# A change to a kernel

A Trainium2 kernel in raw Bass. Each change is traced through the code before it is run; then its result is given, and at the end why.

## The inputs

From the reference program:

~~~python
D_MODEL = 1024
BATCH = 1
SEQ = 512
DEPTH = 1
CHUNK = 64
EPS = 1e-6
A_HEADS = 8
A_HEAD_DIM = 64
A_WIDTH = A_HEADS * A_HEAD_DIM
A_LEFT_CHUNKS = 8
A_MAX_REL = 128
B_HEADS = 8
B_KEY_DIM = 64
B_VAL_DIM = 64
B_KWIDTH = B_HEADS * B_KEY_DIM
B_VWIDTH = B_HEADS * B_VAL_DIM
C_HEADS = 8
C_Q_RANK = 256
C_KV_RANK = 128
C_NOPE = 64
C_ROPE = 32
C_V = 64
C_WIDTH = C_HEADS * C_V
C_QBLOCK = 128
ROPE_BASE = 10000.0
N_BRANCH = 3
BRANCH_WIDTH = 512
D_FF = 4 * D_MODEL
IN_SPLIT_SIZES = (A_WIDTH, A_WIDTH, A_WIDTH,
                  B_KWIDTH, B_KWIDTH, B_VWIDTH, B_VWIDTH,
                  C_Q_RANK, C_KV_RANK, C_ROPE,
                  N_BRANCH * D_MODEL)
IN_COLS = sum(IN_SPLIT_SIZES)
DEPTH_2 = 2
Q_BLOCK = 128
N_MIXERS = 2
SB_HEADS = 16
SB_HEAD_DIM = D_MODEL // SB_HEADS
DIFF_HEADS = 8
DIFF_HEAD_DIM = D_MODEL // (2 * DIFF_HEADS)
DIFF_V_DIM = 2 * DIFF_HEAD_DIM
ROPE_THETA = 500000.0
ROT_DIM = DIFF_HEAD_DIM // 4
D_FF_2 = -(-8 * D_MODEL // (3 * 256)) * 256
def setup_inputs(seed=0):
    out = dict(first_inputs(seed))
    for name, value in second_inputs(seed + 1).items():
        if name != "x":
            out[name + "_2"] = value
    return out
def setup_inputs(seed=0):
    import zlib
    import numpy as np
    out = dict(_drawn_inputs(seed))
    spreads = {}
    factors = {'rel_bias': 3.809,
     'mla_q_norm_g': 8.0,
     'mla_kv_norm_g': 7.627,
     'attn_norm_2': 3.023,
     'q_norm_2': 8.0,
     'k_norm_2': 8.0,
     'lambda_q1_2': 4.648,
     'lambda_k1_2': 3.596,
     'lambda_q2_2': 3.644,
     'lambda_k2_2': 8.0,
     'sub_norm_2': 28.834,
     'ffn_norm_2': 3.21}
    for name, (base, spread) in spreads.items():
        noise = np.random.default_rng([zlib.crc32(name.encode()), seed]).standard_normal(out[name].shape)
        drawn = base * np.exp(spread * noise) if base else spread * noise
        out[name] = __import__('jax').numpy.asarray(drawn.astype(out[name].dtype))
    for name, factor in factors.items():
        out[name] = (out[name] * factor).astype(out[name].dtype)
    return out
~~~

## The kernel

This version passes the check below. Parts that the changes do not touch are left out, as marked.

~~~python
from contextlib import ExitStack
import numpy as np
import concourse.bass as bass
from concourse import mybir
ALU = mybir.AluOpType
ACT = mybir.ActivationFunctionType
F32 = mybir.dt.float32
F32R = mybir.dt.float32r
U32 = mybir.dt.uint32
I32 = mybir.dt.int32
AX = mybir.AxisListType.X
P = 128
# ... lines 13 to 19 left out
CX = {"eps": 0, "one": 1, "invA": 2, "invB": 18}
# ... lines 21 to 24 left out
def const_array():
# ... lines 26 to 48 left out
    c[:, CX["one"]] = 1.0
# ... lines 50 to 85 left out
def interleave(main, side, ratio):
    owed, m, s = 0.0, True, True
    while m or s:
        if m:
            t = next(main, None)
            m = t is not None
            if m:
                yield t
        owed += ratio
        while s and (owed >= 1 or not m):
            owed -= 1
            t = next(side, None)
            s = t is not None
            if s:
                yield t
# ... lines 101 to 103 left out
        self.src, self.ev, self.arg = src, ev, arg
# ... lines 105 to 124 left out
        self.e, self.w, self.t, self.o = lag
    def m(self, i, j=0):
        return self.map0 + self.maps * i + j + 1
    def i(self, i):
        return self.item0 + i + 1
    def turned(self, i):
        return ("at_pa" if i % 2 == 0 else "at_pd"), (self.item0 + i) // 2 + 1
    def head(self, h):
        return self.head0 + h + 1
    def tile(self, y):
        return self.tile0 + y + 1
LATE, SOON = (1, 2, 4, 5), (0, 1, 2, 3)
ATTN = {
    "A": Attn("A", 8, 1, 0, 0, 0, 0, 64, (4, 5, 0), (6, 1), (0, 1, 2, 3), None, "F7", LATE),
    "C0": Attn("C0", 4, 1, 32, 32, 8, 4, 64, (4, 5, 0), (6, 1), (4, 5, 6, 7), None, "F7", LATE),
    "C1": Attn("C1", 4, 1, 48, 48, 12, 6, 64, (4, 5, 0), (6, 1), (4, 5, 6, 7), None, "F7", LATE, 2),
    "D0": Attn("D0", 4, 2, 64, 64, 16, 8, 128, (4, 5), (6,), (0, 1, 2), (3, 4), "F8", SOON),
    "D1": Attn("D1", 4, 2, 80, 96, 20, 12, 128, (4, 5, 0, 1), (6,), (0, 1, 2, 3), (4, 5), "F8", LATE),
}
C_HEADS = (("F1", "F3"), ("F4", "F0"))
SB_X, SB_O = ((4, 5), (0, 6)), (1, 7)
GAIN_OF = ("mix", "ffn", "both", "ffn0", "attn1", "ffn1")
H_OF_NORM = (0, 2, 3, 4, 5, 6)
NORM_OF_H = {e: v for v, e in enumerate(H_OF_NORM)}
COLUMN_OF = {0: 0, 2: 1, 4: 2}
def root_ready(e):
    v = NORM_OF_H[e]
    return ("fin_t", 3) if v == 2 else ("n_r", 2 * v + 2)
class Plan:
    def __init__(self):
        self.steps, self.chunks, self.later, self.brought = [], [], [], set()
        self.banks, self.turn, self.ups = (0, 1, 2, 3), 0, []
        self.make()
        self.count()
    def add(self, *step):
        self.steps.append(step)
    def number(self, units):
        for u in units:
            for key in u.keys():
                u.chunks.append(len(self.chunks))
                self.chunks.append(key)
        return units
    def split(self, n):
        if n in self.brought:
            return []
        self.brought.add(n)
        return [("split", n)]
    def due(self, everything=False):
        for d in self.later:
            d[0] -= 1
        out = []
        while self.later and (everything or self.later[0][0] <= 0):
            out.append(self.later.pop(0)[1])
        return out
    def dense(self, units, more=None):
        n = 0
        for u in units:
            for _ in range(u.n):
                u.banks.append(self.banks[self.turn % len(self.banks)])
                self.turn += 1
            if u.kind == "rows":
                pieces = [(0, j * u.nk + k, j * u.nk + k + 2) for j in range(u.n) for k in range(0, u.nk, 2)]
            else:
                pieces = [(i, a, a + 2) for i in range(4) for a in range(0, 8, 2)]
            for piece in pieces:
                tick = [("mm", u, *piece)] + self.due() + (more or {}).get(n, [])
                n += 1
                if piece[1] == 0:
                    tick += self.split(u.chunks[piece[0]] + 1)
                if piece == pieces[-1]:
# ... lines 195 to 202 stand in the diff
                        self.later += [[1 + tt, ("dn", u, tt)] for tt in range(4)]
                        self.later += [[11 + h, ("dt", u, h)] for h in range(4)]
                yield tick
        rest = self.due(True)
        if rest:
            yield rest
    def run(self, ticks):
        for t in ticks:
            self.steps.extend(t)
    def attn(self, a):
        for n in range(a.nt + a.o + (4 if a.maps == 2 else 1)):
            yield [("at", a, n)]
    def sb(self, g):
        for s in range(19):
            yield [("sb", g, s)]
    def hgrn(self):
        for _ in range(6):
            yield []
        for p in range(4):
            yield [("h_turn", p)]
        for tt in range(4):
            yield [("h_decay", tt)]
        exps = [(p, lv) for p in range(4) for lv in range(1, 8)]
        ends = []
        yield [("h_zero",), ("h_exp", *exps.pop(0))]
        weigh = [(0, 1)]
        for p in range(4):
            for lv in range(8):
                tick = [("h_weigh", *w) for w in weigh]
                weigh = []
                if ends:
                    tick.append(ends.pop(0))
                if lv < 7:
                    tick.append(("h_score", p, lv))
                    if lv == 5:
                        tick.append(("h_state", p))
                else:
                    tick.append(("h_out", p))
                    ends += [(n, p) for n in ("h_sq", "h_ms", "h_fin", "h_low")]
                if exps and lv < 7:
                    tick.append(("h_exp", *exps.pop(0)))
                    if tick[-1][2] < 7:
                        weigh = [tick[-1][1:]]
                yield tick
        for e in ends:
            yield [e]
    def mla(self):
        def steps(g):
            return [[(n, g, i)] for n in ("c_q", "c_kv", "c_qt", "c_kt") for i in range(4)]
        yield []
        yield []
        for j in range(3):
            yield [("c_turn", j)]
        yield [("c_rope",)]
        yield from steps(0)
        second, a = steps(1), ATTN["C0"]
        for i, tick in enumerate(self.attn(a)):
            yield tick + (second.pop(0) if i >= a.nt else [])
        yield from second
        yield from self.attn(ATTN["C1"])
    def gate_up(self, n, y):
        out = []
        for m in range(0, 8, 2):
            gates = [rows(("w_in", 0), 0, 8, 4000 + n * 1024 + (m + j) * P, P, ("h", 0), "gate", at=n * 8 + m + j)
                     for j in range(2)]
            up = rows(("w_branch", n), 0, 4, m * P, 256, (y, 0), "up", n=n, m=m, gates=gates)
            self.ups += [(up, 0), (up, 1)]
            out += gates + [up]
        return out
    def out(self, w, k0, nk, src, norm=None, **arg):
        ncol = 1024 // nk
        return [rows(w, k0, nk, c0, ncol, src, "out", m=c0 // P, norm=norm, **arg) for c0 in range(0, D, ncol)]
    def make(self):
# ... lines 276 to 282 left out
        uF = [cols(win, 2560, 512, h0, "vcopy", to="F0"), cols(win, 2048, 512, h0, "bf")]
        uGA = self.gate_up(0, "yA")
# ... lines 285 to 289 left out
        tile, self.f_tile = 0, []
        for c in range(8):
            self.f_tile.append(tile)
            up = [rows(("w_ff1", 0), 0, 8, c * 512 + j * P, P, ("h", 2), "relu2", f=c, j=j, tile=tile + j) for j in range(4)]
            ff1.append((up, self.out(("w_ff2", 0), 4 * c, 4, ("f", c), norm=2 if c == 7 else None)))
            tile += 4
        for idx, ff, e, norm in ((0, ff2a, 4, 4), (1, ff2b, 6, None)):
            for c in range(6):
                up, k0, nj, f = [], max(4 * c - 2, 0), 4 if c else 2, 8 + 6 * idx + c
                self.f_tile.append(tile)
                for j in range(nj):
                    c0, wk = (k0 + j) * P, (k0 + j) % 8
                    gate = rows(("w_gate_2", idx), 0, 8, c0, P, ("h", e), "fgate", wk=wk)
                    up += [gate, rows(("w_up_2", idx), 0, 8, c0, P, ("h", e), "fup", gate=gate, wk=wk, f=f, j=j,
                                      tile=tile + j)]
                ff.append((up, self.out(("w_down_2", idx), k0, nj, ("f", f), norm=norm if c == 5 else None,
                                        ship=idx == 1 and c == 5)))
                tile += nj
        uq, uk, uv, ud = [], [], [], []
        for g in range(2):
            f = ("F0", "F2", "F3") if g == 0 else ("F4", "F6", "F8")
            uq.append([rows(win2a, 0, 8, g * 512 + j * P, P, ("h", 3), "qcopy", to=f[0], j=j) for j in range(4)])
            uk.append([rows(win2a, 0, 8, 1024 + g * 512 + j * P, P, ("h", 3), "kcopy", to=f[1], j=j) for j in range(4)])
            uv.append([cols(win2a, 2048 + g * 512, 512, ("h", 3), "vcopy", to=f[2])])
            s = (("F0", "F1", "F2"), ("F5", "F3"), "F4") if g == 0 else (("F0", "F5", "F6"), ("F7", "F0"), "F7")
            ud.append([cols(win2b, g * 512, 512, ("h", 5), "dq", raw=s[0][0], to=s[0][1:], gain="qn", at=2 * g),
                       cols(win2b, 1024 + g * 512, 512, ("h", 5), "dq", raw=s[1][0], to=s[1][1:], gain="kn", at=2 * g + 1),
                       cols(win2b, 2048 + g * 512, 512, ("h", 5), "vcopy", to=s[2])])
        uoS = [self.out(("w_out_2", 0), 4 * g, 4, (f"yS{g}", 0), norm=3 if g else None) for g in range(2)]
        uoD = [self.out(("w_out_2", 1), 4 * g, 4, (f"yD{g}", 0), norm=5 if g else None) for g in range(2)]
        self.uA, self.uB, self.uF, self.uGA, self.uC, self.uGB, self.uGC, self.uO = uA, uB, uF, uGA, uC, uGB, uGC, uO
        self.ff1, self.ff2a, self.ff2b, self.uq, self.uk, self.uv, self.ud = ff1, ff2a, ff2b, uq, uk, uv, ud
        self.uoS, self.uoD = uoS, uoD
        def chain(ff):
            out = list(ff[0][0])
            for c in range(1, len(ff)):
                out += ff[c][0] + ff[c - 1][1]
            return out + ff[-1][1]
        for q, g in zip(uB[0:4], uB[4:8]):
            g.arg["before"] = q
        self.tile_unit = [u for c in range(8) for u in ff1[c][0]]
        for ff in (ff2a, ff2b):
            ups = [u for up, _ in ff for u in up if u.ev == "fup"]
            gates = [u for up, _ in ff for u in up if u.ev == "fgate"]
            for gate, up in zip(gates[8:], ups):
                gate.arg["before"] = up
        stages = [uA, uB, uF, uGA, uC, uGB, uGC, uO, chain(ff1), uq[0] + uk[0] + uv[0], uq[1][:3] + uk[1][:3], uv[1],
                  uq[1][3:] + uk[1][3:] + uoS[0], uoS[1], chain(ff2a), ud[0], ud[1], uoD[0], uoD[1], chain(ff2b)]
        for units in stages:
            self.number(units)
        def roots(v, column=False):
            more = {2: [("stat", v), ("root", v)]}
            if v == 2:
                more[3] = [("root2",)]
                more.update({8 + m: [("xfin", m)] for m in range(8)})
            if column:
                more[5] = [("column", v)]
            return more
        self.add("begin")
        self.steps += self.split(0) + [("first", m) for m in range(6)]
        self.steps += self.split(1) + [("first", m) for m in (6, 7)]
        self.add("zero", "F0", "F1")
        self.run(self.dense(uA[:8], roots(0, True) | {6: [("late",)], 9: [("late2",)]}))
        self.banks = (0, 1, 6, 7)
        self.run(self.dense(uA[8:]))
        self.banks = (2, 3)
        self.run(interleave(self.dense(uB), self.attn(ATTN["A"]), 37 / 32))
        self.banks = (0, 1, 2, 3)
        self.run(self.dense(uF[:1]))
        self.banks = (4, 5, 6, 7)
# ... lines 360 to 366 stand in the diff
        self.banks = (2, 3)
        self.run(interleave(self.dense(uGB), self.mla(), 76 / 48))
        self.banks = (0, 1, 2, 3)
        self.run(self.dense(uGC, {10 + 8 * i: [("again", i)] for i in range(4)}))
        self.run(self.dense(uO))
        self.run(self.dense(chain(ff1), roots(1)))
        self.run(self.dense(uq[0] + uk[0], roots(2, True)))
        self.banks = (0, 1, 6, 7)
        self.run(self.dense(uv[0]))
        self.banks = (2, 3)
        first, second = list(self.sb(0)), list(self.sb(1))
        self.run(interleave(self.dense(uq[1][:3] + uk[1][:3]), iter(first[:17]), 17 / 24))
        self.banks = (0, 1, 2, 3)
        self.run(self.dense(uv[1], {1: first[17], 4: first[18], 14: second[0]}))
        self.banks = (2, 3)
        self.run(interleave(self.dense(uq[1][3:] + uk[1][3:] + uoS[0]), iter(second[1:]), 18 / 24))
        self.banks = (0, 1, 2, 3)
        self.run(self.dense(uoS[1]))
        self.run(self.dense(chain(ff2a), roots(3)))
        self.add("zero", "F1", "F2")
        self.banks = (0, 1, 2, 3, 4, 5)
        self.run(self.dense(ud[0], roots(4, True)))
        self.banks = (0, 1, 2, 3)
        self.add("zero", "F5", "F6")
        self.run(interleave(self.dense(ud[1]), self.attn(ATTN["D0"]), 19 / 48))
        self.banks = (2, 3)
        self.run(interleave(self.dense(uoD[0]), self.attn(ATTN["D1"]), 24 / 16))
        self.banks = (0, 1, 2, 3)
        self.run(self.dense(uoD[1]))
        self.run(self.dense(chain(ff2b), roots(5)))
        self.steps = [s for s in self.steps if s[0] != "split" or s[1] < len(self.chunks)]
    def count(self):
        mm = act = dve = sig = xp = scaled = 0
        self.chunk_done = [0] * len(self.chunks)
        self.x_added = {}
        for step in self.steps:
            if step[0] == "mm":
                _, u, i, a, b = step
                if u.kind == "rows" and b % u.nk == 0:
                    mm += 1
                    u.done[b // u.nk - 1] = self.chunk_done[u.chunks[0]] = mm
                if u.kind == "cols" and i < 3 and b == 8:
                    mm += 1
                    self.chunk_done[u.chunks[i]] = mm
                if u.kind == "cols" and i == 3 and a >= 4:
                    mm += 2
                    u.done[a - 4], u.done[a - 3] = mm - 1, mm
                    self.chunk_done[u.chunks[3]] = mm
            elif step[0] == "ev":
                u = step[1]
                for j in range(u.n):
                    if u.ev in ("qsplit", "bq", "bg", "gate", "fgate", "fup"):
                        scaled += 1
                        u.scaled[j] = scaled
                    if u.ev == "relu2":
                        act, dve = act + 1, dve + 1
                    elif u.ev in ("qsplit", "bq", "bg", "gate"):
                        act += 1
                    elif u.ev == "bf":
                        pass
                    elif u.ev in ("vcopy", "c", "dq"):
                        act, dve = act + j % 2, dve + 1 - j % 2
                    elif u.ev == "fgate":
                        act, dve = act + 1, dve + 1
                    else:
                        dve += 1
                    u.act[j], u.dve[j] = act, dve
                    if u.ev == "up" and u.arg["n"]:
                        xp += 1
                        self.x_added[u.arg["n"], u.arg["m"] + j] = xp
# ... lines 437 to 439 left out
            elif step[0] == "bf":
# ... lines 441 to 460 left out
SEMS = """pos gain con con2 x0 x1 x2 x3 bias xr0 xr1 xr2 xr3 cw out raw0 raw1
# ... lines 462 to 465 left out
    bf_z bf_m bf_e bf_l bf_k
# ... lines 467 to 473 left out
        self.e, self.S, self.seen = e, S, {}
    def wait_ge(self, name, n):
        if n > self.seen.get(name, 0):
            self.seen[name] = n
            self.e.wait_ge(self.S[name], n)
# ... lines 479 to 491 left out
        self.W = [sb(f"W{i}", T) for i in range(9)]
# ... lines 493 to 496 left out
        self.bank = [self.ps[:, i * T:(i + 1) * T] for i in range(8)]
# ... lines 498 to 598 left out
def tensor_program(pe, S, B, plan):
    at = Once(pe, S)
# ... lines 601 to 606 left out
    def transposes(bank, ins, rows=P):
# ... lines 608 to 657 left out
        bank, ones = empty(7), B.const("onesD")
# ... lines 659 to 678 left out
        bank = empty(6)
# ... lines 680 to 711 left out
        bank = empty(b)
# ... lines 713 to 744 left out
        bank = empty(6)
# ... lines 746 to 760 left out
        bank = empty(6)
# ... lines 762 to 765 left out
    def h_decay(tt):
        b = 4 + tt % 2
        bank = empty(b)
        at.wait_ge("con2", 16)
        at.wait_ge("bf_l", 4)
# ... lines 771 to 773 left out
        bank = empty(6)
# ... lines 775 to 779 left out
    def h_state(p):
        two = [empty(b) for b in h_pair(p, 7)]
        at.wait_ge("hg_dk", 4)
        for tt in range(4):
            at.wait_ge(*plan.freed(plan.uF[0], tt)[0])
# ... lines 785 to 810 left out
        bank = empty(7)
# ... lines 812 to 828 left out
        bank = empty(6)
# ... lines 830 to 833 left out
        bank = empty((6, 1)[j % 2])
# ... lines 835 to 841 left out
        bank = empty(b)
# ... lines 843 to 852 left out
        bank = empty(b)
# ... lines 854 to 862 left out
        bank = empty(b)
# ... lines 864 to 916 left out
        bank = empty(6)
# ... lines 918 to 929 left out
def scalar_program(act, S, B, plan, load_table):
    at = Once(act, S)
    one, eps = B.const("one", 1), B.const("eps", 1)
    def begin():
        load_table()
    def late():
# ... lines 936 to 942 left out
        act.activation(B.W[6][:, 130:132], B.W[6][:, 128:130], ACT.Exp).then_inc(S["su_a"], 1)
# ... lines 944 to 960 left out
    def root(v):
# ... lines 962 to 964 left out
        act.activation(to, B.bank[7][:], ACT.Ln, bias=eps, scale=1.0).then_inc(S["n_r"], 1)
        at.wait_ge("n_r", 2 * v + 1)
        act.activation(to, to, ACT.Exp, scale=-0.5).then_inc(S["n_r"], 1)
    def root2():
        t = B.fin_root(1)
        at.wait_ge("fin_t", 2)
        act.activation(t, t, ACT.Ln, bias=eps, scale=1.0).then_inc(S["fin_a"], 1)
        at.wait_ge("fin_a", 1)
        act.activation(t, t, ACT.Exp, scale=-0.5).then_inc(S["fin_a"], 1)
    def merge(m):
        if m >= 4:
            at.wait_ge("mm", plan.uGC[-1].end())
        at.wait_ge("x_add", 8 + m + 1)
        act.copy(B.tile(("merged", 1), m)[0], B.xt(m)).then_inc(S["h_hi"], 1)
    def ev(u):
        if u.ev in ("bq", "bg", "gate", "fgate"):
            return sigmoid(u)
        for j in range(u.n):
            bank = B.bank[u.banks[j]]
            if u.ev == "qsplit":
                js = slice(u.arg["j"] * T, (u.arg["j"] + 1) * T)
                at.wait_ge("ev_s", u.scaled[j])
                act.copy(B.F[u.arg["to"][0]][0:64, js], bank[0:64, :])
                act.copy(B.F[u.arg["to"][1]][64:128, js], bank[64:128, :]).then_inc(S["ev_a"], 1)
            elif u.ev in ("vcopy", "dq") and j % 2:
                to = u.arg["to"] if u.ev == "vcopy" else u.arg["raw"]
                at.wait_ge("n_c", COLUMN_OF[NORM_OF_H[u.src[1]]] + 1)
                at.wait_ge("mm", u.done[j])
                act.mul(B.F[to][:, j * T:(j + 1) * T], bank[:], B.column(u.src[1])[:, j:j + 1]).then_inc(S["ev_a"], 1)
            elif u.ev == "c" and j % 2:
                at.wait_ge("n_c", 1)
                at.wait_ge("mm", u.done[j])
                act.mul(B.F["F4"][:, j * 416:(j + 1) * 416], bank[:, 0:416], B.column(0)[:, j:j + 1]).then_inc(S["ev_a"], 1)
            elif u.ev == "relu2":
                n = u.arg["tile"]
                at.wait_ge("ev_d", u.dve[j])
                if n >= 4:
                    at.wait_ge("f_hi", n - 3)
                    at.wait_ge("f_lo", n - 3)
                act.activation(B.W[4 + n % 4][:], B.W[n % 4][:], ACT.Square).then_inc(S["ev_a"], 1)
                at.wait_ge("ev_a", u.act[j])
                high(u, 4 + n % 4)
            elif u.ev == "fup":
                at.wait_ge("ev_d", u.dve[0])
                high(u, u.arg["wk"])
            elif u.ev == "out" and u.arg["norm"] is not None:
                at.wait_ge("ev_d", u.dve[j])
                normed(u.arg["norm"], u.arg["m"] + j)
    def high(u, w):
        js = slice(u.arg["j"] * T, (u.arg["j"] + 1) * T)
        act.copy(B.pair(("f", u.arg["f"]))[0][:, js], B.W[w][:]).then_inc(S["f_hi"], 1)
    def sigmoid(u):
        bank = B.bank[u.banks[0]]
        if u.ev == "gate":
            w = B.W[u.arg["at"] % 4]
            bank = w
        else:
            w = B.W[u.arg["wk"]]
            if "before" in u.arg:
                at.wait_ge("ev_d", u.arg["before"].dve[0])
                if u.ev == "fgate":
                    at.wait_ge("f_lo", u.arg["before"].arg["tile"] + 1)
        at.wait_ge("ev_s", u.scaled[0])
        act.activation(w[:], bank[:], ACT.Exp, scale=-1.0).then_inc(S["ev_a"], 1)
        at.wait_ge("ev_a", u.act[0])
        act.activation(w[:], w[:], ACT.Ln, bias=one).then_inc(S["sig"], 1)
        at.wait_ge("sig", u.sig - 1)
        act.activation(w[:], w[:], ACT.Exp, scale=-1.0).then_inc(S["sig"], 1)
    def bf(u, i):
        k = B.f4("F1")
# ... lines 1035 to 1043 stand in the diff
                act.activation(k[:, n, :], k[:, n, :], ACT.Exp).then_inc(S["bf_k"], 1)
    def attn(a, n):
        if a.maps == 2 and (n - a.o - 1) % 4 == 3 and 0 <= n - a.o - 1 < a.nt:
            h = (n - a.o - 1) // 4
            v, w = a.tile(h) - 8, B.W[7 + h % 2]
            at.wait_ge("d_st", v)
            act.activation(w[:], B.bank[6][:], ACT.Ln, bias=eps, scale=1.0).then_inc(S["d_r"], 1)
            at.wait_ge("d_r", 2 * v - 1)
            act.activation(w[:], w[:], ACT.Exp, scale=-0.5).then_inc(S["d_r"], 1)
        if a.maps == 2 and (n - a.o - 2) % 4 == 3 and 0 <= n - a.o - 2 < a.nt:
            h = (n - a.o - 2) // 4
            at.wait_ge("d_y", a.tile(h) - 8)
            hi = B.R[0 if a.name == "D0" else 2]
            act.copy(hi[:, h * T:(h + 1) * T], B.W[7 + h % 2][:]).then_inc(S["at_yh"], 1)
        if (n - a.o) % 4 == 3 and 0 <= n - a.o < a.nt:
            h = (n - a.o) // 4
            if a.maps == 2:
                at.wait_ge("at_yl", a.tile(h) - 2)
                at.wait_ge("at_o", a.head(h))
                act.activation(B.W[7 + h % 2][:], B.bank[7][:], ACT.Square).then_inc(S["d_sq"], 1)
            elif h % 2:
                y = a.y0 + h // 2
                at.wait_ge("at_o", a.head(h))
                act.copy(B.R[0][:, y * T:(y + 1) * T], B.bank[7][:]).then_inc(S["at_yh"], 1)
        i = n - a.t
        if 0 <= i < a.nt and i % 2 == 0:
            turned(a, i)
        i = n - a.e
        if 0 <= i < a.nt:
            nk = (i % 4 + 1) * P
            for j in range(a.maps):
                slots = a.P1 if j == a.maps - 1 else a.P2
                p = B.W[slots[i % len(slots)]]
                st = B.stat(a.maps * i + j)
                if j == a.maps - 1 and i >= len(slots):
                    at.wait_ge("at_t", a.i(i - len(slots)))
                elif j < a.maps - 1 and i >= len(slots):
                    at.wait_ge("at_w", a.m(i - len(slots), 1))
                b = B.bank[a.X[(a.maps * i + j) % len(a.X)]]
                src = p if a.name == "A" else b
                at.wait_ge("at_m", a.m(i, j))
                act.activation(p[:, 0:nk], src[:, 0:nk], ACT.Exp, bias=st[:, 0:1],
                               accum_out=st[:, 1:2]).then_inc(S["at_e"], 1)
    def turned(a, i):
        h, qt = i // 4, i % 4
        if h:
            at.wait_ge("at_o", a.head(h - 1))
        at.wait_ge("at_t", a.i(i))
        dst = B.f4(a.PT)[:, 0:qt + 1, qt * P:(qt + 1) * P]
        src = B.bank[a.TB[i % len(a.TB)]][:, 0:(qt + 1) * P].rearrange("p (k t) -> p k t", k=qt + 1)
        act.copy(dst, src).then_inc(S["at_pa"], 1)
    def h_decay(tt):
        at.wait_ge("hg_ds", tt + 1)
        act.activation(B.V(tt), B.bank[4 + tt % 2][:], ACT.Exp).then_inc(S["hg_de"], 1)
    def h_exp(p, lv):
        n = 6 * p + lv - 1
        if lv < 7:
            at.wait_ge("hg_k", n - 3)
            at.wait_ge("hg_q", n - 3)
        else:
            at.wait_ge("hg_dk", 4)
            at.wait_ge("hg_o", p)
        at.wait_ge("hg_xs", 7 * p + lv)
        act.activation(B.h_decays(n) if lv < 7 else B.V(2), B.bank[6][:], ACT.Exp).then_inc(S["hg_xe"], 1)
    def h_sq(p):
        at.wait_ge("yb_l", p)
        at.wait_ge("hg_o", p + 1)
        act.activation(B.V(3), B.bank[7][:], ACT.Square).then_inc(S["hg_sq"], 1)
    def h_ms(p):
        w = B.V(3)
        at.wait_ge("hg_ms", p + 1)
        act.activation(w, B.bank[6][:], ACT.Ln, bias=eps, scale=1.0).then_inc(S["hg_r"], 1)
        at.wait_ge("hg_r", 2 * p + 1)
        act.activation(w, w, ACT.Exp, scale=-0.5).then_inc(S["hg_r"], 1)
# ... lines 1118 to 1120 left out
    def c_norm():
# ... lines 1122 to 1129 left out
        act.activation(s[:, :, 2:3], s[:, :, 0:1], ACT.Ln, bias=eps, scale=1.0 / 256).then_inc(S["c_n"], 1)
        act.activation(s[:, :, 3:4], s[:, :, 1:2], ACT.Ln, bias=eps, scale=1.0 / 128).then_inc(S["c_n"], 1)
        at.wait_ge("c_n", 10)
        act.activation(s[:, :, 2:4], s[:, :, 2:4], ACT.Exp, scale=-0.5).then_inc(S["c_n"], 1)
# ... lines 1134 to 1156 left out
    def sb(g, s):
        for hf in range(2):
            if s < 16:
# ... lines 1160 to 1162 left out
                act.activation(w[:, 0:n], w[:, 0:n], ACT.Exp).then_inc(S["sb_e"], 1)
                at.wait_ge("sb_e", 2 * i + 1)
                act.activation(w[:, 0:n], w[:, 0:n], ACT.Ln, bias=one).then_inc(S["sb_e"], 1)
            if hf == 0 and 1 <= s < 17:
                v, _, kt = sb_item(g, s - 1)
                n = T - kt * P
                for i in range(2):
                    at.wait_ge("sb_u", 2 * v + i + 1)
                    act.activation(B.sb_weights(v, i)[:, 0:n], B.bank[SB_X[v % 2][i]][:, 0:n],
                                   ACT.Exp).then_inc(S["sb_w"], 1)
# ... lines 1173 to 1177 left out
    def dn(u, tt):
# ... lines 1179 to 1184 left out
        act.activation(s[:, 0:8], s[:, 0:8], ACT.Ln, bias=eps, scale=1.0 / 64).then_inc(S["dn_r"], 1)
        at.wait_ge("dn_r", 2 * n + 1)
        act.activation(s[:, 0:8], s[:, 0:8], ACT.Exp, scale=-0.5).then_inc(S["dn_r"], 1)
# ... lines 1188 to 1195 left out
    todo = {"begin": begin, "late": late, "split": split, "first": first, "root": root, "root2": root2, "merge": merge, "at": attn,
            "ev": ev, "bf": bf,
# ... lines 1198 to 1202 left out
def vector_program(dve, S, B, plan):
    at = Once(dve, S)
# ... lines 1205 to 1269 left out
        normed_low(0, m)
        if m % 2:
            at.wait_ge("n_sq", m + 1)
            dve.tensor_tensor(B.W[m - 1][:], B.W[m - 1][:], B.W[m][:], ALU.add).then_inc(S["n_add"], 1)
    def normed_low(v, m):
        ms = slice(m * T, (m + 1) * T)
        at.wait_ge("h_hi", 8 * H_OF_NORM[v] + m + 1)
        dve.scalar_tensor_tensor(out=B.hl[:, ms], in0=B.xt(m), scalar=B.gain_of(v, m), in1=B.hh[:, ms].bitcast(F32),
                                 op0=ALU.mult, op1=ALU.subtract).then_inc(S["h_lo"], 1)
    def root(v):
        if v == 2:
            t = B.fin_root(1)
            at.wait_ge("n_r", 6)
            at.wait_ge("fin_st", 1)
            dve.tensor_tensor(t, B.bank[6][:], B.fin_root(0), ALU.mult).then_inc(S["fin_t"], 1)
            at.wait_ge("fin_t", 1)
            dve.tensor_tensor(t, t, B.fin_root(0), ALU.mult).then_inc(S["fin_t"], 1)
    def root2():
        at.wait_ge("fin_a", 2)
        dve.tensor_tensor(B.W[8][:], B.fin_root(0), B.fin_root(1), ALU.mult).then_inc(S["fin_t"], 1)
    def xfin(m):
        at.wait_ge("fin_sq", 8)
        dve.scalar_tensor_tensor(out=B.xt(m), in0=B.xt(m), scalar=B.gain("fin", m), in1=B.fin_root(0), op0=ALU.mult,
                                 op1=ALU.mult).then_inc(S["fin_x"], 1)
        x_done[m] = ("fin_x", m + 1)
    def column(v):
        at.wait_ge("n_ct", COLUMN_OF[v] + 1)
        dve.tensor_copy(B.column(H_OF_NORM[v]), B.bank[6][:, 0:4]).then_inc(S["n_c"], 1)
    def merge(m):
        hi, lo = B.tile(("merged", 1), m)
        at.wait_ge("h_hi", 8 + m + 1)
        low(lo, B.xt(m), hi, "h_lo")
    def scale(u, j, to):
        at.wait_ge(*root_ready(u.src[1]))
        at.wait_ge("mm", u.done[j])
        dve.tensor_tensor(to[:], B.bank[u.banks[j]][:], B.W[8][:], ALU.mult).then_inc(S["ev_s"], 1)
    def ev(u):
        if u.ev == "bf":
            return
        for j in range(u.n):
            bank = B.bank[u.banks[j]]
            if u.ev in ("qsplit", "bq", "bg"):
                scale(u, j, bank)
            elif u.ev == "qcopy":
                js = slice(u.arg["j"] * T, (u.arg["j"] + 1) * T)
                at.wait_ge(*root_ready(u.src[1]))
                at.wait_ge("ev_d", plan.x_at["out", 7])
                at.wait_ge("mm", u.done[j])
                dve.tensor_tensor(B.F[u.arg["to"]][:, js], bank[:], B.W[8][:], ALU.mult).then_inc(S["ev_d"], 1)
            elif u.ev == "kcopy":
                js = slice(u.arg["j"] * T, (u.arg["j"] + 1) * T)
                at.wait_ge(*root_ready(u.src[1]))
                at.wait_ge("mm", u.done[j])
                dve.scalar_tensor_tensor(out=B.F[u.arg["to"]][:, js], in0=bank[:], scalar=0.125, in1=B.W[8][:],
                                         op0=ALU.mult, op1=ALU.mult).then_inc(S["ev_d"], 1)
            elif u.ev in ("vcopy", "dq") and j % 2 == 0:
                to = u.arg["to"] if u.ev == "vcopy" else u.arg["raw"]
                at.wait_ge("n_c", COLUMN_OF[NORM_OF_H[u.src[1]]] + 1)
                at.wait_ge("mm", u.done[j])
                dve.tensor_scalar(B.F[to][:, j * T:(j + 1) * T], bank[:], B.column(u.src[1])[:, j:j + 1], None,
                                  ALU.mult).then_inc(S["ev_d"], 1)
            elif u.ev == "c" and j % 2 == 0:
                at.wait_ge("n_c", 1)
                at.wait_ge("mm", u.done[j])
                dve.tensor_scalar(B.F["F4"][:, j * 416:(j + 1) * 416], bank[:, 0:416], B.column(0)[:, j:j + 1], None,
                                  ALU.mult).then_inc(S["ev_d"], 1)
            elif u.ev == "gate":
                n = u.arg["at"]
                if n >= 4:
                    before, i = plan.ups[n - 4]
# ... lines 1340 to 1347 stand in the diff
                if n >= 4:
                    at.wait_ge("ev_a", plan.tile_unit[n - 4].act[0])
                at.wait_ge(*root_ready(u.src[1]))
                at.wait_ge("mm", u.done[j])
                dve.scalar_tensor_tensor(out=B.W[n % 4][:], in0=bank[:], scalar=0.0, in1=B.W[8][:], op0=ALU.max,
                                         op1=ALU.mult).then_inc(S["ev_d"], 1)
                tile_low(u, B.W[4 + n % 4])
            elif u.ev == "fgate":
                w = B.W[u.arg["wk"]]
                scale(u, j, bank)
                at.wait_ge("ev_s", u.scaled[j])
                at.wait_ge("sig", u.sig)
                dve.tensor_tensor(w[:], bank[:], w[:], ALU.mult).then_inc(S["ev_d"], 1)
            elif u.ev == "fup":
                w = B.W[u.arg["wk"]]
                scale(u, j, bank)
                at.wait_ge("ev_d", u.arg["gate"].dve[0])
                at.wait_ge("ev_s", u.scaled[j])
                dve.tensor_tensor(w[:], bank[:], w[:], ALU.mult).then_inc(S["ev_d"], 1)
                tile_low(u, w)
            elif u.ev == "up":
                ev_up(u, j, bank)
            elif u.ev == "out":
                ev_out(u, j, bank)
    def tile_low(u, w):
        hi, lo = B.pair(("f", u.arg["f"]))
        js = slice(u.arg["j"] * T, (u.arg["j"] + 1) * T)
        at.wait_ge("f_hi", u.arg["tile"] + 1)
        low(lo[:, js], w[:], hi[:, js], "f_lo")
    def ev_up(u, j, bank):
        m, gate = u.arg["m"] + j, u.arg["gates"][j]
        w = B.W[gate.arg["at"] % 4]
        to = w[:] if u.arg["n"] else B.xt(m)
        at.wait_ge("sig", gate.sig)
        at.wait_ge("mm", u.done[j])
        dve.tensor_tensor(to, bank[:], w[:], ALU.mult).then_inc(S["ev_d"], 1)
    def ev_out(u, j, bank):
        m, v = u.arg["m"] + j, u.arg["norm"]
        at.wait_ge("mm", u.done[j])
        if u.arg.get("add"):
            at.wait_ge(f"xr{m // 2}", 16)
            before = B.F[f"F{m // 4}"][:, (m % 4) * T:(m % 4 + 1) * T]
        else:
            at.wait_ge(*x_done[m])
            before = B.xt(m)
        dve.tensor_tensor(B.xt(m), bank[:], before, ALU.add).then_inc(S["ev_d"], 1)
        x_done[m] = ("ev_d", u.dve[j])
        if v is not None:
            normed_low(v, m)
    def ev2(u):
        bank, w = B.bank[u.banks[0]], B.W[u.arg["wk"]]
        js = slice(u.arg["j"] * T, (u.arg["j"] + 1) * T)
        at.wait_ge("sig", u.sig)
        if u.ev == "bg":
            dve.tensor_tensor(B.F["F6"][:, js], bank[:], w[:], ALU.mult).then_inc(S["ev_d"], 1)
        else:
            dve.tensor_tensor(B.F["F4"][:, js], bank[:], w[:], ALU.mult).then_inc(S["ev_d"], 1)
    def bf(u, i):
        lf, k = B.f4("F8"), B.f4("F1")
        if i < 2:
            at.wait_ge("n_c", 1)
            for n in (2 * i, 2 * i + 1):
                bank = B.bank[u.banks[n]]
# ... lines 1411 to 1422 stand in the diff
    def attn(a, n):
        if a.maps == 2:
            attn_norm(a, n)
        elif (n - a.o - 1) % 8 == 7 and 0 <= n - a.o - 1 < a.nt:
            h = (n - a.o - 1) // 4
            ys = slice((a.y0 + h // 2) * T, (a.y0 + h // 2 + 1) * T)
            at.wait_ge("at_yh", a.tile(h // 2))
            low(B.R[1][:, ys], B.bank[7][:], B.R[0][:, ys], "at_yl")
        i = n - a.t
        if 0 <= i < a.nt and i % 2:
            turned(a, i)
        i = n - a.e
        if 0 <= i < a.nt:
            for j in range(a.maps):
                masked(a, i, j)
        i = n - a.w
        if 0 <= i < a.nt:
            weights(a, i)
    def attn_norm(a, n):
        i = n - a.o - 3
        if i % 4 == 3 and 0 <= i < a.nt:
            h = i // 4
            hi, lo = (B.R[0], B.R[1]) if a.name == "D0" else (B.R[2], B.R[3])
            hs = slice(h * T, (h + 1) * T)
            at.wait_ge("at_yh", a.tile(h))
            low(lo[:, hs], B.W[7 + h % 2][:], hi[:, hs], "at_yl")
        i = n - a.o - 2
        if i % 4 == 3 and 0 <= i < a.nt:
            h = i // 4
            w = B.W[7 + h % 2]
            at.wait_ge("d_r", 2 * (a.tile(h) - 8))
            dve.scalar_tensor_tensor(out=w[:], in0=B.bank[7][:], scalar=B.misc_part("subg"), in1=w[:], op0=ALU.mult,
                                     op1=ALU.mult).then_inc(S["d_y"], 1)
    def turned(a, i):
        h, qt = i // 4, i % 4
        if h:
            at.wait_ge("at_o", a.head(h - 1))
        at.wait_ge("at_t", a.i(i))
        dst = B.f4(a.PT)[:, 0:qt + 1, qt * P:(qt + 1) * P]
        src = B.bank[a.TB[i % len(a.TB)]][:, 0:(qt + 1) * P].rearrange("p (k t) -> p k t", k=qt + 1)
        dve.tensor_copy(dst, src).then_inc(S["at_pd"], 1)
    def slot(a, i, j):
        slots = a.P1 if j == a.maps - 1 else a.P2
        return B.W[slots[i % len(slots)]]
    def masked(a, i, j):
        h, nk = i // 4, (i % 4 + 1) * P
        b, src = B.bank[a.X[(a.maps * i + j) % len(a.X)]], B.bank[a.X[(a.maps * i + j) % len(a.X)]]
        at.wait_ge("at_s", a.m(i, j))
        if a.name == "A":
            src, near = slot(a, i, j), min(nk, 256)
            bias = B.x[:, h * 256:(h + 1) * 256]
            at.wait_ge("bias", 16)
            if i >= len(a.P1):
                at.wait_ge("at_t", a.i(i - len(a.P1)))
            if nk > 256:
                dve.tensor_scalar(src[:, 0:nk - 256], b[:, 0:nk - 256], B.gain("far", h), None, ALU.add)
            dve.tensor_tensor(src[:, nk - near:nk], b[:, nk - near:nk], bias[:, 256 - near:256],
                              ALU.add).then_inc(S["at_b"], 1)
        else:
            dve.memset(b[0:64, nk - 64:nk], NEG).then_inc(S["at_b"], 1)
        at.wait_ge("at_b", a.m(i, j))
        dve.tensor_reduce(B.stat(a.maps * i + j)[:, 0:1], src[:, 0:nk], AX, ALU.max, negate=True).then_inc(S["at_m"], 1)
    def weights(a, i):
        nk = (i % 4 + 1) * P
        p, st = slot(a, i, a.maps - 1), B.stat(a.maps * i + a.maps - 1)
        if a.maps == 1:
            at.wait_ge("at_e", a.m(i))
            dve.reciprocal(st[:, 2:3], st[:, 1:2]).then_inc(S["at_r"], 1)
            at.wait_ge("at_r", a.m(i))
            dve.tensor_scalar(p[:, 0:nk], p[:, 0:nk], st[:, 2:3], None, ALU.mult).then_inc(S["at_w"], 1)
# ... lines 1493 to 1633 left out
    todo = {"late": late, "late2": late2, "split": split, "first": first, "root": root, "root2": root2, "xfin": xfin, "column": column,
            "merge": merge, "ev": ev, "ev2": ev2, "bf": bf, "at": attn, "h_turn": h_turn, "h_decay": h_decay, "h_weigh": h_weigh, "h_state": h_state,
# ... lines 1636 to 1640 left out
def gpsimd_program(pool, S, B, plan):
    at = Once(pool, S)
# ... lines 1643 to 1749 left out
    def sb(g, s):
        if 1 <= s < 17 and sb_item(g, s - 1)[2] in (1, 2):
            v, _, kt = sb_item(g, s - 1)
            for hf in range(2):
                both, later = B.sb_logs(kt, hf)[:, (kt + 1) * P:T], B.sb_logs(kt + 1, hf)[:, (kt + 1) * P:T]
                at.wait_ge("sb_u", 2 * v + hf + 1)
                alone()
                pool.tensor_tensor(both, both, later, ALU.add).then_inc(S["sb_sp"], 1)
# ... lines 1758 to 1788 left out
def sync_program(sp, S, B, plan, dram):
    at = Once(sp, S)
# ... lines 1791 to 1813 left out
    def late():
# ... lines 1815 to 1817 left out
        sp.dma_start(B.x[:, 0:2048], dram["bias"]).then_inc(S["bias"], 16)
# ... lines 1819 to 1847 left out
    S = {n: ctx.enter_context(nc.semaphore(n)) for n in SEMS}
    B = Memory(nc, ctx)
# ... lines 1850 to 1875 left out
def kernel(**inputs):
# ... lines 1877 to 1888 left out
    dram = {
# ... lines 1890 to 1893 left out
        "bias": given("in_bias", bias_layout(a["rel_bias"][0])),
# ... lines 1895 to 1902 left out
~~~

## The check

Each version is built for the chip and then run in the instruction-level simulator with its race detector on. The run must end, and the outputs must be finite and agree with the reference within bounds. A version can fail by a data race, a semaphore race, a deadlock, NaN or inf, wrong values, a read of memory that it has not written, or a refusal by the build. The simulator fills memory that was never written with NaN and refuses most reads of bytes that still belong to an earlier tile.

## Change 1, to the kernel above

~~~diff
--- before.py
+++ after.py
@@ -195,8 +195,6 @@
                     tick.append(("ev", u))
                     if u.ev == "up" and u.arg["n"] == 2:
                         self.later += [[2 if u.arg["m"] < 4 else 1000, ("merge", u.arg["m"] + j)] for j in range(2)]
-                    if u.ev == "bf":
-                        self.later += [[1 + i, ("bf", u, i)] for i in range(4)]
                     if u.ev in ("bq", "bg"):
                         self.later.append([1, ("ev2", u)])
                     if u.ev == "dq":
@@ -360,7 +358,7 @@
         self.run(self.dense(uF[1:]))
         self.banks = (0, 1)
         recurrence = list(self.hgrn())
-        self.run(interleave(self.dense(uGA), iter(recurrence[:-4]), 47 / 48))
+        self.run(interleave(self.dense(uGA, {i: [("bf", uF[1], i)] for i in range(4)}), iter(recurrence[:-4]), 47 / 48))
         self.banks = (0, 1, 4, 5)
         self.run(self.dense(uC, {2 + 2 * i: t for i, t in enumerate(recurrence[-4:])}))
         self.add("c_norm")
@@ -1035,9 +1033,9 @@
         if i < 2:
             for n in (2 * i, 2 * i + 1):
                 at.wait_ge("bf_m", n + 1)
-                act.activation(B.W[n][:], B.W[n][:], ACT.Exp).then_inc(S["bf_e"], 1)
+                act.activation(B.W[4 + n][:], B.W[4 + n][:], ACT.Exp).then_inc(S["bf_e"], 1)
                 at.wait_ge("bf_e", 2 * n + 1)
-                act.activation(B.W[n][:], B.W[n][:], ACT.Ln, bias=one).then_inc(S["bf_e"], 1)
+                act.activation(B.W[4 + n][:], B.W[4 + n][:], ACT.Ln, bias=one).then_inc(S["bf_e"], 1)
         else:
             for n in (2 * i - 4, 2 * i - 3):
                 at.wait_ge("ev_d", u.dve[n])
@@ -1340,8 +1338,6 @@
                     at.wait_ge("ev_d", before.dve[i])
                     if before.arg["n"]:
                         at.wait_ge("x_add", plan.x_added[before.arg["n"], before.arg["m"] + i])
-                else:
-                    at.wait_ge("bf_l", 4)
                 scale(u, j, B.W[n % 4])
             elif u.ev == "relu2":
                 n = u.arg["tile"]
@@ -1411,12 +1407,12 @@
                 at.wait_ge("mm", u.done[n])
                 dve.tensor_scalar(bank[:], bank[:], B.column(0)[:, n:n + 1], None, ALU.mult).then_inc(S["bf_z"], 1)
                 at.wait_ge("bf_z", n + 1)
-                dve.tensor_scalar(B.W[n][:], bank[:], -1.0, 30.0, ALU.mult, ALU.min).then_inc(S["bf_m"], 1)
+                dve.tensor_scalar(B.W[4 + n][:], bank[:], -1.0, 30.0, ALU.mult, ALU.min).then_inc(S["bf_m"], 1)
         else:
             for n in (2 * i - 4, 2 * i - 3):
                 bank = B.bank[u.banks[n]]
                 at.wait_ge("bf_e", 2 * n + 2)
-                dve.scalar_tensor_tensor(out=lf[:, n, :], in0=B.W[n][:], scalar=-1.0, in1=bank[:], op0=ALU.mult,
+                dve.scalar_tensor_tensor(out=lf[:, n, :], in0=B.W[4 + n][:], scalar=-1.0, in1=bank[:], op0=ALU.mult,
                                          op1=ALU.min).then_inc(S["bf_l"], 1)
                 at.wait_ge("bf_l", n + 1)
                 dve.tensor_tensor(k[:, n, :], lf[:, n, :], bank[:], ALU.subtract).then_inc(S["ev_d"], 1)
~~~

### Trace

1. The hunks, in order.
 - `dense`: the four `("bf", u, i)` entries are no longer put into `self.later` when unit `bf` is evacuated.
 - `make`: `dense(uGA, ...)` gets `{i: [("bf", uF[1], i)]}` for i = 0..3.
 - ACT `bf`: Exp and Ln work in place on `B.W[4 + n]` instead of `B.W[n]`; semaphores `bf_m` and `bf_e` are unchanged.
 - DVE `gate`: the `else` branch waiting for `bf_l` 4 is removed; it guarded W[0..3].
 - DVE `bf`: the min result is written to W[4+n] and later read from W[4+n]. Banks 4..7, F8, F1, `bf_z`, `bf_l` and `ev_d` are untouched.

2. Is the new step order what the dictionary intends? `uF` holds two units, so `uF[1:]` is the `bf` unit alone, with four banks out of (4,5,6,7). Previously the entries `[1 + i, ...]` were flushed by `rest = self.due(True)` at the end of that dense run. Now tick n of `uGA` is `[("mm", ...)] + self.due() + more.get(n)`, then `split`, then `ev`. A gate has nk = 8, which is 4 ticks with pieces of two. Tick 0 holds mm then bf 0; tick 1 bf 1; tick 2 bf 2; tick 3 mm, bf 3, and only then `("ev", gate 0)`. `uF` is a local name in `make`, and n starts at 0. The run has 4 × (4+4+4) = 48 ticks, so all four keys are met.

3. Does the recurrence overtake? `hgrn` opens with six empty ticks. With ratio 47/48, the first main tick leaves owed at 0.98 and yields no side tick, and after main tick 3 at most three empty side ticks are used. `h_turn` follows bf 3 on every queue, as before.

4. Counts: do `u.dve` values still match? `count` walks `self.steps`, and the engine programs take their waits from its numbers. No unit of `uGA` is evacuated before bf 3, because the first `ev` is later in tick 3. So the sequence of `ev_d` increments is the same as before: vcopy, bf 2 (n = 0, 1), bf 3 (n = 2, 3), then `uGA`. The body of the `bf` branch of `count` is left out.

5. Chain for n = 0. DVE waits `mm` at `u.done[0]`, scales the bank, increments `bf_z`, waits `bf_z` 1, and writes W[4] with `bf_m`. ACT waits `bf_m` 1, runs Exp (`bf_e` 1), waits `bf_e` 1, runs Ln (`bf_e` 2). In bf 2, DVE waits `bf_e` 2 and reads W[4]. For n = 3: W[7], `bf_m` 4, `bf_e` 7 then 8, and DVE waits `bf_e` 8. All four sites were renamed together, so W[4+n] is written under that name before its first read. Operands are SBUF fp32, as before.

6. Can the chain deadlock at its new place? ACT's bf 0 needs only DVE's bf 0, which needs `uF[1]`'s matmuls, already issued on PE. ACT's bf 2 needs `ev_d` from DVE's bf 2, which needs `bf_e` 4 from ACT's bf 0 and bf 1, earlier on ACT. PE's first `uGA` matmuls use banks 0 and 1, not 4..7, so they do not depend on bf. A split at tick 0 stands behind bf 0 on its queues, and bf 0 depends on no later split. No cycle appears.

7. Who held W[4..7] before the DVE write? In attention A, `P1` is (0,1,2,3), so A uses W[0..3]. The `bq` and `bg` units run beside A and use `B.W[wk]`; their `wk` values are in omitted lines. If these are 4..7, ACT's last write there increments `sig`, and DVE's `ev2` waits `sig` and reads w; that read is on DVE. The bf write then follows on DVE behind a wait on `bf_z`, an increment by a later DVE instruction. The Trainium skill gives VectorE a strict FIFO queue and says a next op not held can start early, so FIFO alone would be thin. Here the wait on `bf_z` stands between, and it is met only when an instruction queued after `ev2` has completed. For all four n, the wait `bf_z` n+1 precedes the write.

8. Who takes W[4..7] next? `h_decay` on ACT writes `B.V(tt)`, whose address is left out. Should V be W[4..7], the PE side prints `at.wait_ge("bf_l", 4)` before the decay matmuls. ACT then waits `hg_ds` before writing V. `bf_l` 4 comes from the last DVE read of W[7], and bf_l 1..3 from W[4..6], so all bf reads are finished. C0 and C1 use slots (4,5,6,7), but they run after the whole recurrence. During `uGA` the gates use `at % 4`, W[0..3], so they no longer meet bf data.

9. The removed `bf_l` wait: what else did it cover? It was on DVE's own counter. DVE's bf 3 still executes `at.wait_ge("bf_l", n + 1)` with n = 3, i.e. 4, before gate 0 in the queue, so nothing hangs on the removed line. The gates' own writes to W[0..3]: their previous users were A's items 28..31. DVE's `turned` for i = 31 waits `at_t` 32, so PE's transposes have read those slots; DVE's `weights` writes went before them. ACT's exponentials are behind `at_e`, which DVE waited on. That suspicion closes with the `at_t` line.

10. PSUM: banks 4..7 now stay occupied through tick 3. The gates and ups use (0, 1), so PE does not write the banks under bf. `h_turn` and `h_decay` go through `empty(...)`; its body is left out, but bf still precedes them in the plan, so their relation is unchanged. ACT does not touch those banks in `bf`.

11. F1 and F8: k and lf are written in the same order relative to `h_turn` and `h_decay`. Units of `uGA` write W[0..3] and, for `up` with n = 0, `B.xt(m)`; neither is F1 or F8. No new conflict.

12. Weighing. No printed line yields a fault. The riskiest new access is DVE's write of W[4+n] after the `uB` gates; the wait `at.wait_ge("bf_z", n + 1)` closes it. The later reuse as a possible V tile is closed by PE's wait for `bf_l` 4. What remains open is hidden use of W[4..7], for instance by `h_turn` or `B.V`, and the hidden `count` branch. The forecast is that the version passes.

Verdict before the run: it passes the check (chance of passing: 87 in 100).

### Result

The version passed the check.

## Why change 1 passed

A near version deadlocked:

~~~text
DeadlockException: Deadlock detected!
simulate(): machine quiescent with 10 timeline(s) still parked — deadlock:
  Core 0: DVE waits for an instruction of its own.
  Core 0: DVE is stuck at I-12253 (EventSemaphore, just before kernel.py:1303): bf_l (Sem165) is 2 and must be >= 4. DVE I-12256 (TensorScalarPtr, kernel.py:1417) would add 1, but comes 2 instructions after this wait, on the same engine; 1 more instruction would add to it.
[cut]
~~~

From that version to this one:

~~~diff
--- before.py
+++ after.py
@@ -359,5 +359,5 @@
         self.banks = (0, 1)
         recurrence = list(self.hgrn())
-        self.run(interleave(self.dense(uGA, {1 + i: [("bf", uF[1], i)] for i in range(4)}), iter(recurrence[:-4]), 47 / 48))
+        self.run(interleave(self.dense(uGA, {i: [("bf", uF[1], i)] for i in range(4)}), iter(recurrence[:-4]), 47 / 48))
         self.banks = (0, 1, 4, 5)
         self.run(self.dense(uC, {2 + 2 * i: t for i, t in enumerate(recurrence[-4:])}))
@@ -1034,7 +1034,7 @@
             for n in (2 * i, 2 * i + 1):
                 at.wait_ge("bf_m", n + 1)
-                act.activation(B.W[n][:], B.W[n][:], ACT.Exp).then_inc(S["bf_e"], 1)
+                act.activation(B.W[4 + n][:], B.W[4 + n][:], ACT.Exp).then_inc(S["bf_e"], 1)
                 at.wait_ge("bf_e", 2 * n + 1)
-                act.activation(B.W[n][:], B.W[n][:], ACT.Ln, bias=one).then_inc(S["bf_e"], 1)
+                act.activation(B.W[4 + n][:], B.W[4 + n][:], ACT.Ln, bias=one).then_inc(S["bf_e"], 1)
         else:
             for n in (2 * i - 4, 2 * i - 3):
@@ -1339,6 +1339,4 @@
                     if before.arg["n"]:
                         at.wait_ge("x_add", plan.x_added[before.arg["n"], before.arg["m"] + i])
-                else:
-                    at.wait_ge("bf_l", 4)
                 scale(u, j, B.W[n % 4])
             elif u.ev == "relu2":
@@ -1410,10 +1408,10 @@
                 dve.tensor_scalar(bank[:], bank[:], B.column(0)[:, n:n + 1], None, ALU.mult).then_inc(S["bf_z"], 1)
                 at.wait_ge("bf_z", n + 1)
-                dve.tensor_scalar(B.W[n][:], bank[:], -1.0, 30.0, ALU.mult, ALU.min).then_inc(S["bf_m"], 1)
+                dve.tensor_scalar(B.W[4 + n][:], bank[:], -1.0, 30.0, ALU.mult, ALU.min).then_inc(S["bf_m"], 1)
         else:
             for n in (2 * i - 4, 2 * i - 3):
                 bank = B.bank[u.banks[n]]
                 at.wait_ge("bf_e", 2 * n + 2)
-                dve.scalar_tensor_tensor(out=lf[:, n, :], in0=B.W[n][:], scalar=-1.0, in1=bank[:], op0=ALU.mult,
+                dve.scalar_tensor_tensor(out=lf[:, n, :], in0=B.W[4 + n][:], scalar=-1.0, in1=bank[:], op0=ALU.mult,
                                          op1=ALU.min).then_inc(S["bf_l"], 1)
                 at.wait_ge("bf_l", n + 1)
~~~

The riskiest point is the order of `("bf", uF[1], 3)` and gate 0's `("ev", u)` on the DVE queue. In `dense`, a tick is `[("mm", u, *piece)] + self.due() + (more or {}).get(n, [])`, and `ev` is appended later. Gate 0 has four pieces, so its `ev` falls in tick 3. With keys `i`, tick 3 issues bf 3 first. Its `at.wait_ge("bf_l", n + 1)`, for n = 3, therefore has all four increments issued ahead of gate 0.

The near version used keys `1 + i`. There tick 3 held bf 2, which brings `bf_l` to 2, then gate 0 with `at.wait_ge("bf_l", 4)`, while bf 3 stood in tick 4. DVE thus waited for increments queued behind the wait. The message says the same: `bf_l` "is 2 and must be >= 4", and I-12256 "comes 2 instructions after this wait, on the same engine". The remaining two increments, n = 2 and n = 3, both belong to bf 3.

This version moves bf 3 ahead of gate 0 and also drops the gate's wait. Keys `i` with the wait kept would also put the increments first (not run). The deciding rule, that an in-order engine cannot meet a wait through its own later instruction, comes from the message and agrees with the Trainium skill's page on PSUM, which calls the VectorE queue strict FIFO.

On a chip. No chip run of this version is shown, and a pass in the simulator leaves that open.

The trace in hindsight. The forecast was right. Steps 2 and 9 decided it: bf 3 precedes gate 0's `ev` in tick 3, and DVE reaches `bf_l` 4 before the gate. Recounted: 48 ticks, three side ticks after the fourth main tick, `bf_e` 8 for n = 3 and `at_t` 32 all hold. One step holds a false detail: step 6 draws `bf_e` 4 from ACT's bf 0 and bf 1, but bf 0 alone brings it to 4 with n = 0 and 1, and bf 1 brings 5 to 8. Its conclusion stands, since bf 0 is earlier on ACT. The last step names another access as riskiest, although the order in step 2 is what the near run broke. Step 7 rests on the unprinted `wk` values of `uB`. Step 8 rests on the unprinted address of `B.V`. Steps 4 and 10 lean on the left-out `bf` branch of `count` and the body of `empty`. The pass settles these doubts for the simulator's check only.

To carry over. When deferred work is rescheduled by tick, find the tick that issues the last increment and the tick that issues any wait for it on the same engine. Check their order inside a shared tick as well.
